# Transformer layer with retention, pooling, cross-attention and convolved gated feed-forward

A Trainium2 kernel in Tile, and a series of changes to it. Each change is traced through the code, then its result is given.

The kernel runs one layer over 2048 tokens in two blocks of 1024, with features on the partitions. Matrix products are split into high and low parts and summed by three matmuls in PSUM; the feed-forward products use seven block products per 2×2 block instead of eight. Tokens, weights and results share slices of a large SBUF tile handed out by `Arena`, while small tiles rotate through the tags "sm", "rn", "sb" and "taps", and each PSUM bank is a tag with one slot. Generators placed by `beside` interleave loads and norms with the products. At the end `ordered` builds a dependency graph from the traced instructions, places them in time, and chains each engine's instructions with `NoSync` edges.

## The inputs

The reference program's inputs, by name, type and shape:

~~~text
x: float32 [1, 2048, 1024]
mem: float32 [1, 256, 1024]
positions: int32 [1, 2048]
mix_norm_g: float32 [1, 1024]
w_in: float32 [1, 1024, 2560]
ret_gn_g: float32 [1, 512]
pool_w: float32 [1, 4, 128, 128]
pool_scale: float32 [1, 512]
w_out: float32 [1, 1024, 1024]
xa_norm_g: float32 [1, 1024]
mem_norm_g: float32 [1024]
xa_wq: float32 [1, 1024, 1024]
xa_wkv: float32 [1, 1024, 2048]
xa_wo: float32 [1, 1024, 1024]
ffn_norm_g: float32 [1, 1024]
ffn_w_up: float32 [1, 1024, 5632]
ffn_conv_w: float32 [1, 3, 5632]
ffn_conv_b: float32 [1, 5632]
ffn_w_down: float32 [1, 2816, 1024]
final_norm_g: float32 [1024]
~~~

## The kernel

This version passes the check below. Parts that the changes do not touch are left out, as marked.

~~~python
import bisect
import collections
import math
from contextlib import ExitStack
import concourse.bass as bass
import concourse.tile as tile
from concourse import mybir
from concourse._compat import with_exitstack
F32 = mybir.dt.float32
F32R = mybir.dt.float32r
F16 = mybir.dt.float16
BF16 = mybir.dt.bfloat16
I32 = mybir.dt.int32
AF = mybir.ActivationFunctionType
ALU = mybir.AluOpType
AX = mybir.AxisListType
P = 128
D = 1024
KT = D // P
SEQ = 2048
NMEM = 256
T = 1024
SUB = 512
NB = SEQ // T
NS = T // SUB
HEADS = 4
DFF = 2816
NF = DFF // P
EPS = 1e-6
EARLY, LATE = 3, 3
NG, NFD = 65, 20
FIRST, AHEAD, AHEAD_DOWN = 14, 7, 10
POOLS = (0, 3, 2, 1)
TOP, TOP4 = 15, 13
NORMED = 10
PROB = 13
_PI = 314159265358979323846264338327950288419716939937510582097494459
_PI_DEN = 10**62
# ... lines 39 to 41 left out
    def parts(v, grid):
        hi = Fraction(round(v * 2**grid), 2**grid)
        mid = Fraction(round((v - hi) * 2**21), 2**21)
        return float(hi), float(mid), float(v - hi - mid)
    def residue(v):
        return v - round(v / tau) * tau
    return parts(tau, 9), parts(residue(Fraction(2**20)), 10), parts(residue(Fraction(2**8)), 10), float(1 / tau)
class Arena:
    def __init__(self, width):
        self.width, self.at, self.freed, self.clock, self.low = width, [], {}, 1, 1 << 30
        self.tiles = []
    def add(self, t, slots):
        self.tiles.append(t)
        for i in range(slots):
            self.freed[len(self.at)] = 0
            self.at.append((len(self.tiles) - 1, i))
    def whole(self, i, n):
        w, c = self.at[i]
        if c % n:
            i -= c % n
        return i + n <= len(self.at) and self.at[i + n - 1][0] == w and all(i + j in self.freed for j in range(n))
# ... lines 63 to 86 left out
    def pair(self, j=0, w=SUB):
        at = 2 * SUB * j
        return self.h[:, at : at + w], self.h[:, at + w : at + 2 * w]
    def free(self):
        for j in range(self.n):
            assert self.first + j not in self.arena.freed
            self.arena.freed[self.first + j] = self.arena.clock
            self.arena.clock += 1
BYTES = {"float32": 4, "float32r": 4, "float16": 2, "bfloat16": 2, "int32": 4}
LANES = 64
def _count(ap):
    n = 1
    for _, c in ap[1:]:
        n *= c
    return n
class Operand:
    def __init__(self, a, rings):
# ... lines 104 to 109 left out
        self.dram = self.dram_row is not None or type(t).__name__ != "Tile"
        self.ring = rings.get(t.name)
        self.psum = self.ring is not None and self.ring[0].startswith("bank")
        self.row = 1
        for x in t.shape[1:]:
# ... lines 115 to 171 left out
    def wait(self, later):
        if self.engine == later.engine and not self.dma and not later.dma:
            return self.step if self.engine == "PE" else max(self.step, self.lag - 84)
        return self.lag + 80
class Times:
    def __init__(self):
        self.a, self.b = [], []
    def find(self, t, w):
        i = bisect.bisect_right(self.b, t)
        while i < len(self.a) and self.a[i] < t + w:
            t, i = max(t, self.b[i]), i + 1
        return t
# ... lines 184 to 213 left out
def ordered(tc, rings):
    nodes, last, readers = [], {}, collections.defaultdict(list)
    users, turns = collections.defaultdict(list), collections.defaultdict(list)
    for ins in tc.nc.cur_bb.bb.instructions:
        if "TilePool" in type(ins).__name__:
            continue
        v = Node(ins, rings)
        needs = set()
        for a in v.reads + v.outs:
            if a.ring is not None and a.name not in users:
                tag, bufs = a.ring
                turns[tag].append(a.name)
                if len(turns[tag]) > bufs:
                    needs.update(users[turns[tag][-1 - bufs]])
                if len(turns[tag]) > 1:
                    needs.add(users[turns[tag][-2]][0])
            users[a.name].append(v)
        banks = [a for a in v.reads if a.psum]
        rk, wk = ([k for a in ops for k in a.keys()] for ops in (v.reads, v.outs + banks))
        needs.update(last[k] for k in rk + wk if k in last)
        for k in wk:
            needs.update(readers[k])
        for k in rk:
            readers[k].append(v)
        for k in wk:
            last[k], readers[k] = v, []
        needs.discard(v)
        for u in needs:
            v.before[u] = u.behind[v] = u.wait(v)
        v.i = len(nodes)
        nodes.append(v)
    latest, following = {}, None
    for v in reversed(nodes):
        t = min((latest[u] - d for u, d in v.behind.items()), default=0.0)
        if v.engine == "PE":
            if following is not None:
                t = min(t, latest[following] - v.step)
            following = v
        latest[v] = t
    def forwards(rank):
        return _placed(sorted(nodes, key=lambda v: (rank[v], v.i)), lambda v: v.before.items(), lambda v: v.hold)
    at = forwards(latest)
    back = _placed(
        sorted(nodes, key=lambda v: (-at[v], -v.i)),
        lambda v: [(u, u.step - v.step + d) for u, d in v.behind.items()],
        lambda v: [(r, v.step - off - w, w) for r, off, w in v.hold],
    )
    at = forwards({v: -t - v.step for v, t in back.items()})
    before = {}
    for v in sorted(nodes, key=lambda v: (at[v], v.i)):
        if v.engine in before:
            tc.add_manual_dep(
                v.ins,
                before[v.engine].ins.name,
                mybir.DependencyInfo(mybir.DependencyClass.NoSync, mybir.DependencyReason.DATA),
                reason="order",
            )
        before[v.engine] = v
@with_exitstack
def trunk(ctx, tc, xT, memT, pos, w_qkgu, w_v, wkv, wqT, wo, wout_r, wout_p, poolT, w_up, w_dn, vecs, consts, outT):
    nc = tc.nc
    pe, act, dve, pool, sp = nc.tensor, nc.scalar, nc.vector, nc.gpsimd, nc.sync
    cp = ctx.enter_context(tc.tile_pool(name="cp", bufs=1))
    smp = ctx.enter_context(tc.tile_pool(name="smp", bufs=10))
    psp = ctx.enter_context(tc.tile_pool(name="psp", bufs=1, space=bass.MemoryType.PSUM))
    drp = ctx.enter_context(tc.tile_pool(name="drp", bufs=1, space=bass.MemoryType.DRAM))
    names = iter(range(1 << 20))
    nm = lambda s: f"{s}{next(names)}"
    def tile_of(tag, shape, dtype=F32):
        return cp.tile(shape, dtype, tag=tag, name=nm(tag))
    S = Arena(SUB)
    S.add(tile_of("G", [P, NG * SUB]), NG)
    FD = Arena(T)
# ... lines 287 to 291 left out
    def vec(n):
        nonlocal o
        o += n
        return vc[:, o - n : o]
# ... lines 296 to 301 left out
    def cst(n):
        nonlocal o
        o += n
        return cs_t[:, o - n : o]
# ... lines 306 to 310 left out
    decay = [math.exp(v * P) for v in lg]
    turns = {"dram": {}}
    def dram(name, shape):
        t = drp.tile(shape, F32, tag=name, name=name)
        turns["dram"][t.name] = math.prod(shape[shape.index(P) + 1 :])
        return t
    def ring(t, tag, bufs):
        turns[t.name] = tag, bufs
        return t
    X1d = dram("X1d", [NB, KT, P, T])
    X2d = dram("X2d", [NB, KT, P, T])
    Yd = dram("Yd", [KT, P, T])
    Gd = dram("Gd", [NB, NF, P, T])
    Md = dram("Md", [2, KT, P, SUB])
    VWd = dram("VWd", [KT, P, KT, P])
    rope_d = dram("rope_d", [NB, 3, P, SUB])
    WPd = dram("WPd", [KT, P, 4, P])
    WUd = dram("WUd", [EARLY + LATE, 7, P, SUB])
    WDd = dram("WDd", [3, KT // 2, 7, P, SUB])
    state = tile_of("state", [P, HEADS, P])
    halo = tile_of("halo", [P, EARLY + LATE, 2, 2])
    phalo = tile_of("phalo", [P, 4, 16])
    ones = tile_of("ones", [P, P])
    ones16 = tile_of("ones16", [P, P], BF16)
    sq = tile_of("sq", [P, 320])
    sq_at = [0]
    scl_t = tile_of("scl_t", [P, 400])
    scl_at = [0]
    dve.memset(ones, 1.0)
    dve.memset(ones16, 1.0)
    dve.memset(phalo, 0.0)
    def column(n=1):
        scl_at[0] += n
        assert scl_at[0] <= 400
        return scl_t[:, scl_at[0] - n : scl_at[0]]
    def counts(n=1):
        sq_at[0] += n
        assert sq_at[0] <= 320
        return sq[:, sq_at[0] - n : sq_at[0]]
    rings = {"mm": [0, 1, 2, 3], "aux": [4, 5, 6], "side": [7]}
    def bank(kind):
        i = rings[kind].pop(0)
        rings[kind].append(i)
        return ring(psp.tile([P, SUB], F32, tag=f"bank{i}", name=nm(kind)), f"bank{i}", 1)
    SUM_ENG = SQ_ENG = pool
    def mmps():
        return bank("mm")
    def aux():
        return bank("aux")
    def small(n=4):
        t = ring(smp.tile([P, 8], F32, tag="sm", name=nm("sm")), "sm", 10)
        return t[:, :n]
    def tt(eng, out, a, b, op):
        return eng.tensor_tensor(out=out, in0=a, in1=b, op=op)
    def ts(eng, out, a, s1, op0, s2=None, op1=None):
        if op1 is None:
            eng.tensor_scalar(out=out, in0=a, scalar1=s1, scalar2=None, op0=op0)
        else:
            eng.tensor_scalar(out=out, in0=a, scalar1=s1, scalar2=s2, op0=op0, op1=op1)
    def stt(out, a, s, b, op0=ALU.mult, op1=ALU.add):
        dve.scalar_tensor_tensor(out=out, in0=a, scalar=s, in1=b, op0=op0, op1=op1)
    def bcast(v, n):
        return v.rearrange("p (a o) -> p a o", o=1).to_broadcast([P, v.shape[1], n])
    def squared(src, col):
        junk = S.take()
        act.activation(junk.f[:, : src.shape[-1]], src, AF.Square, accum_out=col)
        junk.free()
    def power(cols, top):
        s, inv = column(), column()
        e, b = small(1), ring(smp.tile([P, 1], BF16, tag="sb", name=nm("sb"), bufs=4), "sb", 4)
        if cols.shape[1] > 1:
            with nc.allow_low_precision("a bound within one part in 256"):
                dve.reduce_sum(out=b, in_=cols, axis=AX.X)
        else:
            dve.tensor_copy(b, cols)
        ps = bank("side")[:, :1]
        pe.matmul(ps, ones16, b, start=True, stop=True)
        ts(dve, e.bitcast(I32), ps.bitcast(I32), 24, ALU.logical_shift_right)
        ts(dve, s.bitcast(I32), e.bitcast(I32), -float(1 << 23), ALU.mult, float((189 + top) << 23), ALU.add)
        ts(dve, inv.bitcast(I32), e.bitcast(I32), float(1 << 23), ALU.mult, float((65 - top) << 23), ALU.add)
        return s, inv
    def high(src, hi, scale=None):
        if scale is None:
            act.activation(hi, src, AF.Copy)
        else:
            act.activation(hi, src, AF.Identity, scale=scale)
    def low(src, hi, lo, scale=None):
        if scale is None:
            tt(dve, lo, src, hi, ALU.subtract)
        else:
            stt(lo, src, scale, hi, ALU.mult, ALU.subtract)
    def cut(src, pr, scale=None):
        high(src, pr[0], scale)
        low(src, *pr, scale)
    def passes(ps, lhs, rhs, start, stop, more=False):
        (lh, ll), (rh, rl) = lhs, rhs
        pe.matmul(ps, lh, rh, start=start, stop=False, skip_group_check=more)
        pe.matmul(ps, lh, rl, start=False, stop=False, skip_group_check=more)
        pe.matmul(ps, ll, rh, start=False, stop=stop, skip_group_check=more)
    def load(src, far=False):
        r = S.take(far=far)
        sp.dma_start(r.f[:, : src.shape[-1]], src)
        return r
    def rsqrt(y, v):
        t = small(v.shape[1])
        ts(dve, y.bitcast(I32), v.bitcast(I32), -0.5, ALU.mult, 1597463007.0, ALU.add)
        for _ in range(3):
            tt(dve, t, y, y, ALU.mult)
            stt(t, t, -0.5, v, ALU.mult, ALU.mult)
            stt(y, t, 1.5, y, ALU.add, ALU.mult)
    def stats(sums):
        cols = [ap[:, t * P : (t + 1) * P] for ap in sums for t in range(ap.shape[1] // P)]
        n = len(cols)
        ps = bank("side")
        for t, ap in enumerate(cols):
            pe.matmul(ps[:, t : t + 1], ap, one, start=True, stop=True)
        v, y = small(n), ring(smp.tile([P, 8], F32, tag="rn", name=nm("rn"), bufs=3), "rn", 3)[:, :n]
        ts(dve, v, ps[:, :n], 1.0 / D, ALU.mult, EPS, ALU.add)
        rsqrt(y, v)
        return y
    def diagonals(y, d=None):
        n = y.shape[1]
        d = d or S.take()
        tt(dve, d.f[:, : n * P].rearrange("p (a b) -> p a b", a=n), ident.rearrange("p (o b) -> p o b", o=1).to_broadcast([P, n, P]), bcast(y, P), ALU.mult)
        return d, n * P
    def spread(d):
        d, n = d
        ps = bank("side")[:, :n]
        pe.matmul(ps, ones, d.f[:, :n], start=True, stop=True)
        d.free()
        return ps
    def tokens_norm(acc, out, scale=1.0):
        y = stats([r.f for r in acc])
        for r in acc:
            r.free()
        yield
        yield
        ds = [diagonals(y[:, 4 * s : 4 * s + 4]) for s in range(NS)]
        yield
        yield
        for s in range(NS):
            ps = spread(ds[s])
            r = S.take()
            act.activation(r.f, ps, AF.Copy, scale=scale)
            out.append(r)
            yield
    def squares(n, src, acc, eng):
        if n == 0:
            act.activation(acc, src, AF.Square)
        else:
            q = S.take()
            act.activation(q.f, src, AF.Square)
            tt(eng, acc, acc, q.f, ALU.add)
            q.free()
    behind, sides = [iter(())], []
    def finish():
        for _ in behind[0]:
            pass
    def beside(gen, rate=1.0, after=0):
        sides.append([gen, rate, -after * rate])
    def drain(gen=None):
        for s in list(sides):
            if gen is None or s[0] is gen:
                for _ in s[0]:
                    pass
                sides.remove(s)
# ... lines 477 to 508 left out
    def want(key, srcs, top=TOP):
        waiting.append((key, srcs, top))
    def flat(ap):
        return ap.rearrange("p k n -> p (k n)")
    def want_tile(key, src):
        want(key, [flat(src[:, 4 * h : 4 * h + 4]) for h in range(2)])
# ... lines 515 to 537 left out
    def split_r(src, hi, lo, on=act):
        if on is act:
            act.activation(hi, src, AF.Copy)
        else:
            dve.tensor_copy(hi, src)
        tt(dve, lo, src, hi.bitcast(F32), ALU.subtract)
    vwq, mq = counts(16), counts(16)
    def folded_weights():
# ... lines 546 to 580 left out
        rn = smp.tile([P, 4], F32, tag="rnm", name="rnm", bufs=1)[:, :2]
        def memory_norm():
# ... lines 583 to 593 left out
            yield
            dve.tensor_copy(rn, stats([s_m.f[:, :NMEM]]))
            s_m.free()
            d = diagonals(rn)
            yield
            act.activation(rm.f[:, :NMEM], spread(d), AF.Copy)
# ... lines 600 to 615 left out
        def keep(dst, t, n):
            sp.dma_start(dst, t.f.rearrange("p (n c) -> p n c", n=n))
            t.free()
        def tiles4(d, nh, k):
            return d[4 * nh : 4 * nh + 4, :, k, :].rearrange("n p c -> p n c")
# ... lines 621 to 669 left out
        for h in range(HEADS):
            dp = [row_pairs(wo[(2 * h + dt) * P : (2 * h + dt + 1) * P, :]) for dt in range(2)]
            for mt in range(2):
                for nh in range(2):
# ... lines 674 to 679 left out
                    if nh:
                        act.activation(t.f, ps, AF.Identity, scale=rn[:, mt : mt + 1])
                    else:
                        ts(dve, t.f, ps, rn[:, mt : mt + 1], ALU.mult)
                    squared(t.f, vwq[:, at : at + 1])
                    keep(tiles4(VWd, nh, 2 * h + mt), t, 4)
# ... lines 686 to 726 left out
    def x_tile(b, k, s):
        return xT[k * P : (k + 1) * P, b * T + s * SUB : b * T + (s + 1) * SUB]
# ... lines 729 to 736 left out
    def xpair(X, k, s):
        return X[k, s].pair()
# ... lines 739 to 757 left out
    def rope_tables(b):
# ... lines 759 to 764 left out
        A, B1, B2, S_, N_ = (S.take() for _ in range(5))
        a, b1, b2, sm, n = (v.f for v in (A, B1, B2, S_, N_))
        b3 = pt.f
        def rnd(out, src, grid):
            m = 1.5 * 2.0 ** (23 + grid)
            ts(dve, out, src, m, ALU.add, -m, ALU.add)
# ... lines 771 to 780 left out
        yield
        stt(sm, b1, r20[0] * 2.0**-20, b3)
        stt(sm, b2, r8[0] * 2.0**-8, sm)
        yield
        def turns(out, src):
            m = 1.5 * 2.0**23
            ts(dve, out, src, inv_tau, ALU.mult, m, ALU.add)
            ts(dve, out, out, -m, ALU.add)
        turns(n, sm)
        stt(sm, n, -tau[0], sm)
        for i in (1, 2):
            yield
# ... lines 793 to 795 left out
        yield
        tt(dve, sm, sm, a, ALU.add)
        turns(n, sm)
        yield
        for i in range(3):
            stt(sm, n, -tau[i], sm)
        yield
        ts(dve, sm, sm, 3.1415925, ALU.min, -3.1415925, ALU.max)
        for v in (pt, A):
            v.free()
        act.activation(b2, sm, AF.Sin)
        act.activation(b1, sm, AF.Sin, scale=-1.0)
        stt(n, sm, -1.0, sm, ALU.mult, ALU.max)
        act.activation(sm, n, AF.Sin, bias=half_pi, scale=-1.0)
        N_.free()
        for i, r in enumerate((S_, B1, B2)):
# ... lines 812 to 874 left out
        def gate_evac(s, ps, inv):
            iv = inv
            act.activation(gs[s].f, ps, AF.Silu, scale=iv)
# ... lines 878 to 882 left out
    def retention(b, h, qkg, v, mix, col):
        q, k, gs = qkg
        st = state[:, h]
        def part(ap, c):
            return ap[:, c * P : (c + 1) * P]
        def four(ap):
            return ap.rearrange("p (c i) -> p c i", c=4)
        class Half:
            def __init__(self, s):
                self.s = s
            def ch(self, r, c):
                return part(r[self.s].f, c)
            def vch(self, c):
                return part(v.f, h * KT + 4 * self.s + c)
# ... lines 897 to 918 left out
            def values(self):
# ... lines 920 to 924 left out
                stt(st, self.cur[3], decay[h], part(self.kv, 3))
                ss, rr = small(), small()
                for c in range(4):
                    act.activation(part(self.pr.f, c), part(y, c), AF.Square, accum_out=ss[:, c : c + 1])
# ... lines 929 to 956 left out
    def pool_group(b, g, X, mix, col):
        def evac(s, ps, inv):
            iv = inv
            on = pool if s else dve
            u, *bufs = [S.take(2) for _ in range(3 if g else 2)]
            act.activation(u.f[:, 16 : 16 + SUB], ps, AF.Identity, scale=iv)
            act.activation(u.f[:, 0:16], phalo[:, g], AF.Copy)
            act.activation(phalo[:, g], u.f[:, SUB : SUB + 16], AF.Copy)
            src, lo = u, 1
            for i in range(g + 1):
                sh = 1 << i
                dst = bufs[i % 2]
                tt(on, dst.f[:, lo : 16 + SUB], src.f[:, lo : 16 + SUB], src.f[:, lo - sh : 16 + SUB - sh], ALU.add)
                src = dst
# ... lines 971 to 980 left out
            squared(out.f, col[:, 8 + 2 * g + s : 8 + 2 * g + s + 1])
            for r in (u, *bufs):
                r.free()
        unit(("in", 12 + g), lambda k, s: xpair(X, k, s), evac, gains["mix"][1])
# ... lines 985 to 1019 left out
    def attention(b, X, M, prob):
# ... lines 1021 to 1023 left out
        def turn(hp, t, e):
# ... lines 1025 to 1030 left out
            e.free()
        late = None
        for i in range(2 * KT):
            hp, t = divmod(i, KT)
# ... lines 1035 to 1042 left out
            step()
            mx, sm = small(2), small(2)
            dve.reduce_max(out=mx, in_=ps.rearrange("p (h m) -> p h m", h=2), axis=AX.X)
            ts(dve, mx, mx, nscl, ALU.mult)
            e = S.take()
            for j in range(2):
                act.activation(e.f[:, j * NMEM : (j + 1) * NMEM], ps[:, j * NMEM : (j + 1) * NMEM], AF.Exp,
                               bias=mx[:, j : j + 1], scale=scl, accum_out=sm[:, j : j + 1])
            dve.reciprocal(sm, sm)
            for j in range(2):
                ej = e.f[:, j * NMEM : (j + 1) * NMEM]
                ts(dve, ej, ej, sm[:, j : j + 1], ALU.mult, float(1 << PROB), ALU.mult)
            if late is not None:
                turn(*late)
            late = hp, t, e
        def end():
            turn(*late)
            yield
        return end()
# ... lines 1062 to 1085 left out
        def put(i, r):
            xc[i, j] = S.take()
            cut(r.f, xc[i, j].pair(), scale)
# ... lines 1089 to 1114 left out
    def after(n, f):
        due_at.append((clock[0] + n, f))
    def due():
        for w in [w for w in due_at if w[0] <= clock[0]]:
            if w in due_at:
                due_at.remove(w)
                w[1]()
    class Member:
        def __init__(self, key, loads, halves, blocks, source=None, sink=None):
            self.source, self.sink = source, sink
            self.key, self.loads, self.n, self.blocks = key, loads, halves, blocks
            self.raw, self.banks, self.made = {}, {}, {}
# ... lines 1127 to 1137 left out
        def weigh(self):
            if self.key not in scales:
                scales[self.key] = power(self.sums, TOP4)
            self.up, self.inv = scales[self.key]
# ... lines 1142 to 1149 left out
            a11, a12, a21, a22 = (self.raw[k].f[:, :w] for k in ((0, 0), (0, 1), (1, 0), (1, 1)))
            if i == 1:
                tt(SUM_ENG, a21, a21, a22, ALU.add)
            elif i == 2:
                tt(SUM_ENG, a11, a21, a11, ALU.subtract)
            elif i == 4:
                tt(SUM_ENG, a21, a22, a11, ALU.subtract)
            elif i == 5:
                tt(SUM_ENG, a12, a12, a11, ALU.subtract)
            self.made[i] = S.take()
            cut((a11, a21, a11, a12, a21, a12, a22)[i], self.made[i].pair(w=w), self.up)
            if self.sink is not None:
                sp.dma_start(self.sink[i][:, :w], self.made[i].f[:, :w])
            for k in {4: [(1, 0)], 5: [(0, 1), (0, 0)], 6: [(1, 1)]}.get(i, ()):
                self.raw[k].free()
        def product(self, i, xcs):
            w = self.n * P
            pr = self.made[i].pair(w=w)
            for b in self.blocks:
                at = "ABACABA"[i], b
                if i in (0, 1, 3):
                    self.banks[at] = mmps()
                ps = self.banks[at]
                for j in range(self.n):
                    lhs = [v[:, j * P : (j + 1) * P] for v in pr]
                    passes(ps, lhs, xcs[b][i, j].pair(), j == 0 and i in (0, 1, 3), j == self.n - 1, i in (2, 4, 5, 6))
                self.evac(i, b, ps)
                between()
            self.made[i].free()
    class Up(Member):
        def __init__(self, f, blocks, **kept):
            super().__init__(("up", f), [flat(w_up[f + g * NF]) for g in range(2)], 4, blocks, **kept)
            self.f, self.c = f, {}
        def place(self, g):
            self.a[g] = S.take(2 * len(self.blocks))
        def quarter(self, g, b, s):
            at = (b - self.blocks[0]) * T + s * SUB
            return self.a[g].f[:, at : at + SUB]
        def evac(self, i, b, ps):
            if i == 0 and b == self.blocks[0]:
                self.a = {}
                self.place(0)
                t3 = vc[:, cw_at : cw_at + 6 * NF].rearrange("p (j g f) -> p j g f", j=3, g=2)[:, :, :, self.f]
                self.inv2 = scales.get(("up2", self.f))
                if self.inv2 is None:
                    self.inv2 = scales["up2", self.f] = column()
                    tt(dve, self.inv2, self.inv, gains["ffn"][1], ALU.mult)
                self.taps = ring(smp.tile([P, 6], F32, tag="taps", name=nm("taps"), bufs=4), "taps", 4)
                ts(dve, self.taps.rearrange("p (j g) -> p j g", j=3), t3, self.inv2, ALU.mult)
            elif i == 4 and b == self.blocks[0]:
                self.place(1)
            gate = [self.quarter(0, b, s) for s in range(2)]
            val = [self.quarter(1, b, s) for s in range(2)] if i >= 4 else None
            if i == 0:
                act.activation(gate[0], ps, AF.Copy)
            elif i == 2:
                act.activation(gate[1], ps, AF.Copy)
            elif i == 3:
                tt(dve, gate[0], gate[0], ps, ALU.add)
            elif i == 4:
                act.activation(val[1], ps, AF.Copy)
                tt(dve, val[1], val[1], self.banks["B", b], ALU.add)
            elif i == 5:
                tt(dve, gate[1], gate[1], ps, ALU.add)
                pending.extend(self.conv(0, b))
            elif i == 6:
                act.activation(val[0], ps, AF.Copy)
                pending.extend(self.conv(1, b))
        def conv(self, g, b):
            f = self.f + g * NF
            at = (b - self.blocks[0]) * T
            tap = [self.taps[:, 2 * j + g : 2 * j + g + 1] for j in range(3)]
            alone = len(self.blocks) == 1
            e = None
            if alone:
                e = halo[:, self.f if self.f < EARLY else self.f - NF + EARLY + LATE, g]
            def one():
                a = self.a[g].f
                c = self.c[g, b] = S.take(2)
                act.activation(c.f, a[:, at : at + T], AF.Identity, bias=cb[:, f : f + 1], scale=tap[2])
                if alone and b == 0:
                    act.activation(e, a[:, T - 2 : T], AF.Copy)
            def behind_by(d):
                a, c = self.a[g].f, self.c[g, b].f
                if at:
                    stt(c, a[:, at - d : at + T - d], tap[2 - d], c)
                else:
                    stt(c[:, d:], a[:, : T - d], tap[2 - d], c[:, d:])
                    if b:
                        stt(c[:, :d], e[:, 2 - d : 2], tap[2 - d], c[:, :d])
            def three():
                behind_by(2)
                if b == self.blocks[-1]:
                    self.a[g].free()
            def four():
                c = self.c[g, b].f
                act.activation(c, c, AF.Silu)
            def five():
                c, d = self.c[0, b], self.c[1, b]
                tt(dve, d.f, d.f, c.f, ALU.mult)
                c.free()
# ... lines 1251 to 1254 left out
                junk.free()
                sp.dma_start(Gd[b, self.f], d.f)
                d.free()
            return [one, lambda: behind_by(1), three] + ([five, six] if g else [four])
    class Down(Member):
        def __init__(self, b, j, at, k0, halves, **kept):
            super().__init__(("dn", j, at), [flat(w_dn[2 * j + g][:, k0 : k0 + 2 * halves]) for g in range(2)], halves, [b], **kept)
            self.b, self.j, self.at = b, j, at
        def evac(self, i, b, ps):
            if i == 0:
                self.inv2 = column()
                tt(dve, self.inv2, self.inv, gscale[b, self.at][1], ALU.mult)
                if self.at == 0:
                    for q in range(4):
                        Y[b, self.j, q] = S.take()
            def take(q, ps):
                y = Y[b, self.j, q].f
                if self.at == 0 and i in (0, 2, 4, 6) and ps is self.banks["A", b]:
                    act.activation(y, ps, AF.Identity, scale=self.inv2)
                else:
                    stt(y, ps, self.inv2, y)
            if i != 1:
                take((0, None, 1, 0, 3, 1, 2)[i], ps)
            if i == 4:
                take(3, self.banks["B", b])
            if i == 0 and self.at == 1:
                took[self.j] = 0
                for q in range(4):
                    later.append(lambda q=q: self.residual(q))
            if self.at < 2:
                return
            if i == 0 and self.j == KT // 2 - 1 and b + 1 == NB:
                spare.extend(S.take() for _ in range(4))
            if i == 3:
                assert took[self.j] == 4
            if i in (3, 4, 5):
                pending.append(lambda: self.out({3: 0, 4: 3, 5: 1}[i]))
                if i == 5 and self.j == KT // 2 - 1 and b + 1 == NB:
                    while pending:
                        pending.pop(0)()
                    self.half = self.norm_half(1)
            elif i == 6:
                if self.j == KT // 2 - 1:
                    while pending:
                        pending.pop(0)()
                    self.out(2)
                    if b + 1 == NB:
                        self.last_outputs(*self.half)
                        self.last_outputs(*self.norm_half(0))
                    else:
                        self.norm()
                else:
                    pending.append(lambda: self.out(2))
        def residual(self, q):
            b = self.b
            t = load(X2d[b, 2 * self.j + q // 2][:, q % 2 * SUB : (q % 2 + 1) * SUB])
            y = Y[b, self.j, q].f
            def add():
                tt(dve, y, y, t.f, ALU.add)
                t.free()
                took[self.j] += 1
            after(2, add)
        def out(self, q):
            b = self.b
            if not sums:
                sums.extend([None] * NS)
            n, s = 2 * self.j + q // 2, q % 2
            v = Y[b, self.j, q]
            if sums[s] is None:
                sums[s] = S.take()
                act.activation(sums[s].f, v.f, AF.Square)
            else:
                squares(1, v.f, sums[s].f, dve)
            act.activation(v.f, v.f, AF.Identity, scale=fing[:, n : n + 1])
            if b + 1 < NB:
                sp.dma_start(Yd[n][:, s * SUB : (s + 1) * SUB], v.f)
                v.free()
        def outputs(self, n, s):
            return outT[n * P : (n + 1) * P, self.b * T + s * SUB : self.b * T + (s + 1) * SUB]
        def norm(self):
            rb, done = [], list(sums)
            sums.clear()
            def steps():
                yield from tokens_norm(done, rb)
                for n in range(KT):
                    for s in range(NS):
                        t = load(Yd[n][:, s * SUB : (s + 1) * SUB])
                        yield
                        tt(dve, t.f, t.f, rb[s].f, ALU.mult)
                        sp.dma_start(self.outputs(n, s), t.f)
                        t.free()
                for r in rb:
                    r.free()
            beside(steps(), 1.0)
        def norm_half(self, s):
            ps = spread(diagonals(stats([sums[s].f]), spare.pop()))
            r = spare.pop()
            act.activation(r.f, ps, AF.Copy)
            return s, ps, r
        def last_outputs(self, s, ps, r):
            for n in range(KT):
                v = Y[self.b, n // 2, n % 2 * 2 + s].f
                if n % 3 == 2:
                    tt(pool, v, v, r.f, ALU.mult)
                else:
                    tt(dve, v, v, ps, ALU.mult)
                (act if n % 2 else sp).dma_start(self.outputs(n, s), v)
# ... lines 1362 to 1371 left out
    def down_tokens(b, at, k0, halves, xc):
        c = gsq[b][:, k0 : k0 + 2 * halves]
        gscale[b, at] = power(c, TOP4)
        yield
        for j in range(halves):
            four = {}
            for g in range(2):
                for s in range(NS):
                    four[g, s] = load(Gd[b, k0 + j + g * halves][:, s * SUB : (s + 1) * SUB])
            yield
            yield from seven(four, j, xc, gscale[b, at][0])
    class Round:
        def __init__(self, members, free, prep=None, n=None):
            self.members, self.free, self.prep, self.n = members, free, prep, n
    def run(rounds, xcs_of):
        items = [(r, m, i) for r, rd in enumerate(rounds) for m in rd.members for i in range(7)]
        members = [m for rd in rounds for m in rd.members]
        made, fetched = 0, 0
        for at, (r, m, i) in enumerate(items):
            rd = rounds[r]
            if m is rd.members[0] and i == 0:
                if rd.prep is not None:
                    drain(rd.prep)
                if r + 1 < len(rounds) and rounds[r + 1].prep is not None:
                    beside(rounds[r + 1].prep, rounds[r + 1].n)
            while made < len(items) and made <= max(at + (AHEAD_DOWN if isinstance(m, Down) else AHEAD), FIRST):
                _, m2, i2 = items[made]
                while fetched < len(members) and (not m2.raw or (fetched <= members.index(m2) + 1 and i2 >= 3)):
                    members[fetched].fetch()
                    fetched += 1
                m2.make(i2)
                made += 1
            m.product(i, xcs_of[r])
            if m is rd.members[-1]:
                for b in rd.free:
                    for j in range(m.n):
                        xcs_of[r][b].pop((i, j)).free()
        while pending or due_at or later:
            between()
        drain()
    gsq = [counts(NF) for _ in range(NB)]
    gscale, took, Y, spare = {}, {}, {}, []
    X, XA, XC = ([{} for _ in range(NB)] for _ in range(3))
# ... lines 1415 to 1417 left out
    def want_inputs():
        for h in range(HEADS):
            for n in (8 + h, h, 4 + h):
                want_tile(("in", n), w_qkgu[n])
        for g in POOLS:
            want_tile(("in", 12 + g), w_qkgu[12 + g])
# ... lines 1424 to 1438 left out
    def want_outputs():
        for n in range(KT):
            want(("out", n), [flat(wout_r[n]), flat(WPd[n])])
# ... lines 1442 to 1448 left out
    def attend(b):
        acc2[b] = [S.take() for _ in range(NS)]
        for n in range(KT):
            residual_unit(b, n, ("vw", n), lambda k, s: prob[b][k // 4].pair(k % 4 * NS + s), lambda n, s: X1d[b, n][:, s * SUB : (s + 1) * SUB], X2d, x2[b], acc2[b])
        for r in prob[b].values():
            r.free()
    todo = folded_weights()
    def folded(n):
        for _ in range(n):
            next(todo, None)
# ... lines 1459 to 1484 left out
    def opened(h):
        if h == 0:
            beside(x_block(1, X[1]), 0.7)
        elif h == 1:
            beside(rope_tables(1), 0.5)
# ... lines 1490 to 1499 left out
    M = {}
# ... lines 1501 to 1511 left out
    for b in range(NB):
        last = attention(b, XA[b], M, prob[b])
        for r in XA[b].values():
            r.free()
        drain()
        for _ in last:
            pass
        if b:
            for r in M.values():
                r.free()
        attend(b)
        if b == 0:
            beside(mlp_tokens(0, acc2[0], x2[0], XC[0]), 1.5, 4)
    drain()
    rings.update(mm=[0, 1, 2, 3, 4, 5, 6], side=[7])
    def rounds():
        both = list(range(NB))
        out, xcs = [], []
        def add(members, free, prep=None, n=None, xc=XC):
            out.append(Round(members, free, prep, n))
            xcs.append(xc)
        early, late = range(EARLY), range(NF - LATE, NF)
        kept = lambda f: WUd[f if f < EARLY else f - NF + EARLY + LATE]
        parts = list(enumerate(((0, 3), (6, 4), (14, 4))))
        def down_weights():
            for at, (k0, n) in parts:
                for j in range(KT // 2):
                    m = Down(0, j, at, k0, n, sink=WDd[at, j])
                    m.fetch()
                    for _ in range(3):
                        yield
                    for i in range(7):
                        m.make(i)
                        m.made[i].free()
                        yield
        add([Up(f, [0], sink=kept(f)) for f in early], [])
        add([Up(f, [1], source=kept(f)) for f in early], [], mlp_tokens(1, acc2[1], x2[1], XC[1]), 48 / (7 * EARLY))
        add([Up(f, both) for f in range(EARLY, NF - LATE)], [])
        add([Up(f, [0], sink=kept(f)) for f in late], [0], down_weights(), 0.52)
        add([Up(f, [1], source=kept(f)) for f in late], [1])
        for b in both:
            for at, (k0, n) in parts:
                xc = {}
                rate = (8 * n + 2) / (7 * len(out[-1].members))
                add([Down(b, j, at, k0, n, source=WDd[at, j]) for j in range(KT // 2)], [b], down_tokens(b, at, k0, n, xc), rate, {b: xc})
        return out, xcs
    run(*rounds())
    ordered(tc, turns)
_INS = ["xT", "memT", "pos", "w_qkgu", "w_v", "wkv", "wqT", "wo", "wout_r", "wout_p", "poolT", "w_up", "w_dn", "vecs", "consts"]
def _constants():
    import numpy as np
    lg = np.log1p(-(2.0 ** (-5 - np.arange(HEADS)))).astype(np.float32).astype(np.float64)
    i = np.arange(P, dtype=np.float64)
    dh = float(P) ** -0.5
    causal = i[None, :] >= i[:, None]
    cols = [np.eye(P), np.ones((P, 1))]
    for h in range(HEADS):
        cols.append(np.where(causal, np.exp(-lg[h] * (i + 1.0))[:, None] * dh, 0.0))
    xi = np.exp(lg[None, :] * (i[:, None] + 1.0))
    cols += [xi, xi * xi / P, np.exp(lg[None, :] * (P - 1.0 - i[:, None])) * dh]
    step = np.float32(-math.log(10000.0)) * np.arange(0, P, 2, dtype=np.float32) / np.float32(P)
    freq = np.exp(step.astype(np.float64)).astype(np.float32)
    ulp = np.zeros(P // 2, np.int32)
    ulp[[13, 22, 28, 35, 42, 54]] = 1
    ulp[[7, 46, 56, 61]] = -1
    freq = (freq.view(np.int32) + ulp).view(np.float32)
    cols += [np.concatenate([freq, freq])[:, None], np.full((P, 1), math.pi / 2)]
    cols.append(np.broadcast_to(1.0 / np.arange(1.0, 17.0), (P, 16)))
    return np.concatenate([c.astype(np.float32) for c in cols], axis=1)
def _layout(inputs):
    import numpy as np
    a = {k: np.asarray(v) for k, v in inputs.items()}
    def tiles(w):
        k, n = w.shape
        return w.reshape(k // P, P, n // P, P).transpose(2, 1, 0, 3)
    def cols(v):
        return v.reshape(-1, P).T
    w_in, w_out = a["w_in"][0], a["w_out"][0]
    r = HEADS * P
    per = [cols(a[n].reshape(-1)) for n in ("mix_norm_g", "xa_norm_g", "mem_norm_g", "ffn_norm_g", "final_norm_g", "pool_scale", "ret_gn_g")]
    per += [cols(a["ffn_conv_w"][0, j]) for j in range(3)] + [cols(a["ffn_conv_b"][0])]
    got = {
        "xT": a["x"][0].T,
        "memT": a["mem"][0].T,
        "pos": a["positions"],
        "w_qkgu": np.concatenate([tiles(w_in[:, : 2 * r]), tiles(w_in[:, 3 * r :])], axis=0),
        "w_v": w_in[:, 2 * r : 3 * r].reshape(KT, P, r),
        "wkv": tiles(a["xa_wkv"][0]),
        "wqT": a["xa_wq"][0].T,
        "wo": a["xa_wo"][0],
        "wout_r": tiles(w_out[:r]),
        "wout_p": w_out[r:].reshape(4, P, D),
        "poolT": a["pool_w"][0].transpose(0, 2, 1),
        "w_up": tiles(a["ffn_w_up"][0]),
        "w_dn": tiles(a["ffn_w_down"][0]),
# ... lines 1607 to 1610 left out
def kernel(**inputs):
# ... lines 1612 to 1616 left out
    args = [nc.dram_tensor(n, arrays[n].shape, mybir.dt.from_np(arrays[n].dtype), kind="ExternalInput").ap() for n in _INS]
    args.append(nc.dram_tensor("outT", (D, SEQ), F32, kind="ExternalOutput").ap())
    with tile.TileContext(nc, schedule_with_timeline_sim=True) as tc:
        trunk(tc, *args)
    r = run_bass_kernel_spmd(nc, [arrays], core_ids=[0])
    return np.ascontiguousarray(r.results[0]["outT"].T)[None]
~~~

## The check

Each version is built for the chip and then run in the instruction-level simulator with its race detector on. The run must end, and the outputs must be finite and agree with the reference within bounds. A version can fail by a data race (a PSUM bank conflict among them), a semaphore race, a deadlock, NaN or inf, wrong values, a read of memory that it has not written, or a refusal by the build. The simulator fills memory that was never written with NaN and refuses most reads of bytes that still belong to an earlier tile. Tile gives a tile its slot at its first write; tiles of one tag take their slots in the order in which the code first writes them, while other ready work may be reordered; a deadlock over slots is found when the kernel is built.

## Change 1, to the kernel above

~~~diff
--- before.py
+++ after.py
@@ -1299,8 +1299,9 @@
                         pending.pop(0)()
                     self.out(2)
                     if b + 1 == NB:
+                        late = self.norm_half(0)
                         self.last_outputs(*self.half)
-                        self.last_outputs(*self.norm_half(0))
+                        self.last_outputs(*late)
                     else:
                         self.norm()
                 else:
~~~

The change calls `self.norm_half(0)` before `self.last_outputs(*self.half)` instead of after it, and keeps its result in `late`. Two things are to be checked: whether the `ps` in `self.half` can be read to its end before bank 7, the only "side" bank, is written for another tile, and whether `spare` holds enough free tiles for both `norm_half` calls before any output is multiplied.

`rings` gives "side" only `[7]`, and `bank` registers each bank with one slot. `norm_half(1)` leaves its `ps` there with two users traced: the `spread` matmul and `act.activation(r.f, ps, AF.Copy)`. `last_outputs` adds six `tt(dve, v, v, ps, ALU.mult)`, since n = 2 and 5 go to `pool` with `r.f`. These six are now traced after the four `stats` matmuls of `norm_half(0)`. When `ordered` meets the first of these matmuls, `users` holds only the first two, so no edge puts the six before it. In the ranking the last of the six, which follow one another because `wk` includes `banks`, heads only a store, while `ts(dve, v, ps[:, :n], 1.0 / D, ALU.mult, EPS, ALU.add)` heads `rsqrt`, `diagonals`, `spread`, a multiply and a store. The `dve` chain therefore holds a read behind `ts`.

The circle closes: the first `stats` matmul needs bank 7's only slot, the slot waits for all six reads, a read waits behind `ts`, and `ts` waits for the matmul.

`spare` receives four tiles and each `norm_half` pops two, so that place holds.

Verdict: it deadlocks.

Result: the version deadlocked.

~~~text
DeadlockException: Deadlock detected!
Tile side965_18450 (needed by I-18451, InstMatmult from kernel.py::426) is waiting for a slot of tag 'bank7' of pool 'psp' (bufs=1); all of that tag's slots are held by side964_18431.
If the tiles on a line above must be live at the same time, raise bufs= for their tag or give some of them another tag.
  line 1620, in kernel: with tile.TileContext(nc, schedule_with_timeline_sim=True) as tc:
~~~

## Change 2, to the kernel above

This one passes the check and is taken as given; a later change starts from it.

~~~diff
--- before.py
+++ after.py
@@ -424,7 +424,7 @@
         ps = bank("side")
         for t, ap in enumerate(cols):
             pe.matmul(ps[:, t : t + 1], ap, one, start=True, stop=True)
-        v, y = small(n), ring(smp.tile([P, 8], F32, tag="rn", name=nm("rn"), bufs=3), "rn", 3)[:, :n]
+        v, y = small(n), smp.tile([P, 8], F32, tag="rn", name=nm("rn"), bufs=3)[:, :n]
         ts(dve, v, ps[:, :n], 1.0 / D, ALU.mult, EPS, ALU.add)
         rsqrt(y, v)
         return y
~~~

## Change 3, on top of change 2

~~~diff
--- before.py
+++ after.py
@@ -1194,7 +1194,7 @@
                 if self.inv2 is None:
                     self.inv2 = scales["up2", self.f] = column()
                     tt(dve, self.inv2, self.inv, gains["ffn"][1], ALU.mult)
-                self.taps = ring(smp.tile([P, 6], F32, tag="taps", name=nm("taps"), bufs=4), "taps", 4)
+                self.taps = smp.tile([P, 6], F32, tag="taps", name=nm("taps"), bufs=4)
                 ts(dve, self.taps.rearrange("p (j g) -> p j g", j=3), t3, self.inv2, ALU.mult)
             elif i == 4 and b == self.blocks[0]:
                 self.place(1)
~~~

The change allocates `self.taps` straight from `smp`, without the `ring` call that records the "taps" tag and its four buffers in `turns`. Two things are to be checked: whether the fixed order places the reads of `self.taps` in `conv`, on both engines, before the first write four "taps" tiles later, and whether successive "taps" tiles are first written in code order.

`conv` reads a "taps" tile as `scale=tap[2]` on `act` and as `tap[2 - d]` on `dve`. With no entry in `turns`, `a.ring` is None, so `needs` gets neither the users of the tile four back nor the first write of the tile before. Tiles 1 to 3 serve f = 0, 1, 2 on block 0; tiles 4 to 6 serve the same f on block 1. Tile 5's write needs only `t3` and the `inv2` of f = 1, so nothing holds it behind tile 1's reads.

The order of first writes breaks sooner. `scales.get(("up2", self.f))` hands tile 4 the `inv2` of f = 0, ready when tile 1's write is. Tile 3 needs the `inv2` of f = 2, whose `power` has bank 7 two turns later, each turn a matmul and a `dve` read. Sorted by placed time, tile 4's write is chained before tile 3's on `dve`. The tag's code order makes 4 wait for 3, and the chain makes 3 wait for 4, with slots still free. Tile 5's `inv2` comes a turn later, so its fault is not reached.

Verdict: it deadlocks.

Result: the version deadlocked.

~~~text
DeadlockException: Deadlock detected!
  line 1619, in kernel: with tile.TileContext(nc, schedule_with_timeline_sim=True) as tc:
~~~

## Change 4, to the kernel above

~~~diff
--- before.py
+++ after.py
@@ -1299,8 +1299,9 @@
                         pending.pop(0)()
                     self.out(2)
                     if b + 1 == NB:
+                        late = self.norm_half(0)
                         self.last_outputs(*self.half)
-                        self.last_outputs(*self.norm_half(0))
+                        self.last_outputs(*late)
                     else:
                         self.norm()
                 else:
@@ -1556,7 +1557,6 @@
                 add([Down(b, j, at, k0, n, source=WDd[at, j]) for j in range(KT // 2)], [b], down_tokens(b, at, k0, n, xc), rate, {b: xc})
         return out, xcs
     run(*rounds())
-    ordered(tc, turns)
 _INS = ["xT", "memT", "pos", "w_qkgu", "w_v", "wkv", "wqT", "wo", "wout_r", "wout_p", "poolT", "w_up", "w_dn", "vecs", "consts"]
 def _constants():
     import numpy as np
~~~

The change computes `late = self.norm_half(0)` ahead of `self.last_outputs(*self.half)` and removes the call `ordered(tc, turns)`, so no manual order edges are added. Two things are to be checked: whether Tile can schedule all reads of the `ps` in `self.half` before the next first write of bank 7, and whether all other tags sharing slots can be scheduled without the edges from `ordered`.

`norm_half(1)` leaves `ps` in bank 7, which has one slot. After the copy into `r`, its readers are six `tt(dve, v, v, ps, ALU.mult)`, for every n but 2 and 5. The next first write of the bank is the first `stats` matmul of `norm_half(0)`, now earlier in the code than the six. They need only `ps` and `Y` tiles for s = 1, which `out` had scaled before `norm_half(1)`. `norm_half(0)` touches `sums[0]` and its own two `spare` tiles, so it feeds none of them. With no chain on `dve`, the six run while the matmul waits, and the slot is released.

The removed edges are `NoSync`, so no wait for data goes with them. `last_outputs` allocates nothing, so every tag keeps its sequence of tiles and the data dependencies stay the same. Slots of a tag are granted in code order, so scheduling one ready instruction never makes another unready. The order that builds the kernel above meets every constraint that remains; hence scheduling ready work in any order reaches the end.

Verdict: it passes the check.

Result: the version passed the check.
